# A change to a kernel

A Trainium2 kernel in Tile for eight cores. Each change is traced through the code before it is run; then its result is given, and at the end why.

## The inputs

From the reference program:

~~~python
D_MODEL = 1024
BATCH = 1
SEQ = 512
DEPTH = 1
ATTN_HEADS = 8
ATTN_HEAD_DIM = D_MODEL // 16
ATTN_WIDTH = ATTN_HEADS * ATTN_HEAD_DIM
RET_HEADS = 4
RET_HEAD_DIM = D_MODEL // 8
RET_WIDTH = RET_HEADS * RET_HEAD_DIM
MIX_WIDTH = ATTN_WIDTH + RET_WIDTH
N_IN_SLICES = 7
MOBA_BLOCK = 256
MOBA_TOPK = 3
Q_BLOCK = 128
RET_CHUNK = 256
REL_BUCKETS = 32
REL_MAX_DIST = 128
ROPE_BASE = 10000.0
N_GROUPS = 4
EXPERTS_PER_GROUP = 8
N_EXPERTS = N_GROUPS * EXPERTS_PER_GROUP
D_EXPERT = D_MODEL // 2
TOP_K_INNER = 2
ALPHA = (2.0 * DEPTH) ** 0.25
BETA = (8.0 * DEPTH) ** -0.25
LN_EPS = 1e-5
kernel_name = "hymba_moba_retnet_hmoe_deepnorm"
_drawn_inputs = setup_float32
def setup_float32(seed: int = 0) -> dict:
    key = jax.random.key(0)
    ks = jax.random.split(key, 16)
    f32 = jnp.float32
    x = jax.random.normal(ks[0], (BATCH, SEQ, D_MODEL), f32)
    w_in = jax.random.normal(ks[1], (DEPTH, D_MODEL, N_IN_SLICES * ATTN_WIDTH), f32) * D_MODEL ** -0.5
    col = jnp.arange(N_IN_SLICES * ATTN_WIDTH) // ATTN_WIDTH
    v_cols = (col == 2) | (col == 5)
    w_in = w_in * jnp.where(v_cols, BETA, 1.0).astype(f32)
    attn_out_gain = 1.0 + 0.02 * jax.random.normal(ks[2], (DEPTH, ATTN_WIDTH), f32)
    rel_bias_table = 0.5 * jax.random.normal(ks[3], (REL_BUCKETS, ATTN_HEADS), f32)
    w_out = jax.random.normal(ks[4], (DEPTH, MIX_WIDTH, D_MODEL), f32) * MIX_WIDTH ** -0.5 * BETA
    ln1_g = 1.0 + 0.02 * jax.random.normal(ks[5], (DEPTH, D_MODEL), f32)
    ln1_b = 0.02 * jax.random.normal(ks[6], (DEPTH, D_MODEL), f32)
    w_router_group = jax.random.normal(ks[7], (DEPTH, D_MODEL, N_GROUPS), f32) * D_MODEL ** -0.5
    b_router_group = 0.01 * jax.random.normal(ks[8], (DEPTH, N_GROUPS), f32)
    w_router_expert = jax.random.normal(ks[9], (DEPTH, D_MODEL, N_EXPERTS), f32) * D_MODEL ** -0.5
    b_router_expert = 0.01 * jax.random.normal(ks[10], (DEPTH, N_EXPERTS), f32)
    w_gate_up = jax.random.normal(ks[11], (DEPTH, N_EXPERTS, D_MODEL, 2 * D_EXPERT), f32) * D_MODEL ** -0.5 * BETA
    w_down = jax.random.normal(ks[12], (DEPTH, N_EXPERTS, D_EXPERT, D_MODEL), f32) * D_EXPERT ** -0.5 * BETA
    ln2_g = 1.0 + 0.02 * jax.random.normal(ks[13], (DEPTH, D_MODEL), f32)
    ln2_b = 0.02 * jax.random.normal(ks[14], (DEPTH, D_MODEL), f32)
    return {"x": x, "w_in": w_in, "attn_out_gain": attn_out_gain, "rel_bias_table": rel_bias_table,
            "w_out": w_out, "ln1_g": ln1_g, "ln1_b": ln1_b, "w_router_group": w_router_group,
            "b_router_group": b_router_group, "w_router_expert": w_router_expert,
            "b_router_expert": b_router_expert, "w_gate_up": w_gate_up, "w_down": w_down,
            "ln2_g": ln2_g, "ln2_b": ln2_b}
def setup_float32(seed=0):
    import zlib
    import numpy as np
    out = dict(_drawn_inputs(seed))
    spreads = {}
    factors = {'attn_out_gain': 23.628,
     'ln1_b': 2.678,
     'b_router_group': 63.271,
     'b_router_expert': 56.269,
     'ln2_g': 7.446,
     'ln2_b': 7.87}
    for name, (base, spread) in spreads.items():
        noise = np.random.default_rng([zlib.crc32(name.encode()), seed]).standard_normal(out[name].shape)
        drawn = base * np.exp(spread * noise) if base else spread * noise
        out[name] = __import__('jax').numpy.asarray(drawn.astype(out[name].dtype))
    for name, factor in factors.items():
        out[name] = (out[name] * factor).astype(out[name].dtype)
    return out
def setup_inputs():
    return {k: jnp.asarray(v).astype(jnp.bfloat16) for k, v in setup_float32(0).items()}
~~~

## The kernel

This version passes the check below. Lines that stand in the diff are not repeated here, as marked.

~~~python
import math
import numpy as np
import ml_dtypes
import concourse.bass as bass
from concourse import mybir
BF = mybir.dt.bfloat16
F32 = mybir.dt.float32
U32 = mybir.dt.uint32
I32 = mybir.dt.int32
ALU = mybir.AluOpType
ACT = mybir.ActivationFunctionType
AX = mybir.AxisListType
ET = mybir.EngineType
GROUPS = [list(range(8))]
ALPHA = 2.0 ** 0.25
# ... lines 16 to 26 stand in the diff
    c["ident"] = np.eye(128, dtype=np.float32).astype(bf)
    c["anti"] = np.eye(128, dtype=np.float32)[::-1].copy().astype(bf)
    half = 64
    inv = 10000.0 ** (-np.arange(half, dtype=np.float64) / half)
    ang = np.arange(512, dtype=np.float64)[None, :] * inv[:, None]
    cos = np.cos(ang)
    sin = np.sin(ang)
    rope = np.zeros((128, 2, 512), np.float64)
    rope[:64, 0] = cos
    rope[64:, 0] = cos
    rope[:64, 1] = sin
# ... lines 38 to 49 stand in the diff
    dist = 255 - np.arange(384)
    n = np.maximum(dist, 0)
    nf = np.maximum(n, 1).astype(np.float32)
    large = 16 + (np.log(nf / np.float32(16)) / np.float32(math.log(128 / 16)) * np.float32(16)).astype(np.int32)
    large = np.minimum(large, 31)
    bucket = np.where(n < 16, n, large)
    oh = np.zeros((32, 384), np.float32)
    oh[bucket, np.arange(384)] += 1.0
    oh[31] -= 1.0
    c["boh"] = oh.astype(bf)
    c["bmask"] = np.where(dist < 0, NEG, 0.0).astype(np.float32)[None, :]
    pair = np.zeros((128, 128), np.float32)
    for a in range(128):
        for b in range(128):
            if a % 64 == b % 64:
                pair[a, b] = 1.0
    c["pair"] = pair
    tri = np.zeros((128, 2, 128), np.float32)
    for a in range(128):
        for b in range(128):
            if a // 64 == b // 64:
                tri[a, 1, b] = 1.0
# ... lines 72 to 78 stand in the diff
    out = outs[0]
    V, S, T, G = nc.vector, nc.scalar, nc.tensor, nc.gpsimd
    cst = {k: nc.inline_tensor(v, name="c_" + k) for k, v in _consts().items()}
    pid = nc.partition_id()
    x = ins["x"][0]
    win = ins["w_in"][0].rearrange("(k p) (s c) -> p k s c", p=128, s=7)
    with tc.sbuf_pool(name="sb", bufs=1) as sb, tc.psum_pool(name="ps", bufs=8) as pp, \
            tc.sbuf_pool(name="wk", bufs=2) as wk:
        def bank(dt=F32):
            n = 512 if dt == F32 else 1024
            return pp.tile([128, n], dt, name="bank", tag="bank")
# ... lines 90 to 162 stand in the diff
        V.tensor_tensor(out=urow[:], in0=pv[0:1, 0:384], in1=bmask[:], op=ALU.add)
        udr = nc.dram_tensor("u_scratch", [1, 384], BF)
        G.dma_start(out=udr[:, :], in_=urow[:])
# ... lines 166 to 171 stand in the diff
            for k in range(8):
                T.transpose(pt[:, 128 * k:128 * k + 128], x4[:, i, 128 * k:128 * k + 128], ident[:])
            src = pt[:].rearrange("p (k t) -> p k t", k=8)
            if i % 2 == 0:
                V.tensor_copy(xT[:, :, 128 * i:128 * i + 128], src)
            else:
                S.copy(xT[:, :, 128 * i:128 * i + 128], src)
        pqk = bank()
        for k in range(8):
            T.matmul(pqk[:], lhsT=wqk[:, k].rearrange("p a b -> p (a b)"), rhs=xT[:, k], start=(k == 0), stop=(k == 7))
        qT = sb.tile([64, 512], BF, name="qT")
        kT = sb.tile([64, 512], BF, name="kT")
        S.mul(qT[:], pqk[0:64, :], 0.125)
        V.tensor_copy(kT[:], pqk[64:128, :])
        vv = sb.tile([128, 4, 128], BF, name="vv")
        snd = sb.tile([128, 4, 192], BF, name="snd")
        th = sb.tile([128, 4, 64], F32, name="th")
        for i in range(4):
            pvv = bank()
            for k in range(8):
                T.matmul(pvv[:, 0:192], lhsT=xT[:, k, 128 * i:128 * i + 128],
                         rhs=wv[:, k].rearrange("p a b -> p (a b)"), start=(k == 0), stop=(k == 7))
            V.tensor_copy(vv[:, i], pvv[:, 0:128])
            S.activation(th[:, i], pvv[:, 128:192], ACT.Tanh, scale=0.5)
            V.tensor_scalar(th[:, i], th[:, i], 0.5, 0.5, op0=ALU.mult, op1=ALU.add)
            V.tensor_tensor(out=snd[:, i, 128:192], in0=th[:, i], in1=pvv[:, 128:192], op=ALU.mult)
        rT = []
        for j in range(2):
# ... lines 200 to 209 stand in the diff
            V.tensor_tensor(out=b[64:128], in0=raw[0:64], in1=rope[0:64, 1], op=ALU.mult)
            V.tensor_tensor(out=r[:], in0=a[:], in1=b[:], op=ALU.add)
            rT.append(r)
        rqT, rkT = rT
        for i in range(4):
            n = 128 * (i + 1)
            ps = bank()
            T.matmul(ps[:, 0:n], lhsT=qT[:, 128 * i:128 * i + 128], rhs=kT[:, 0:n], start=True, stop=False)
            if i == 0:
                T.matmul(ps[:, 0:128], lhsT=anti[:], rhs=toe[:, 128:256], start=False, stop=True)
            else:
                T.matmul(ps[:, n - 256:n], lhsT=anti[:], rhs=toe[:], start=False, stop=True)
            nm = wk.tile([128, 1], F32, name="nm")
            V.tensor_reduce(out=nm[:], in_=ps[:, 0:n], axis=AX.X, op=ALU.max, negate=True)
            pe = wk.tile([128, 512], BF, name="pe")
            rs = wk.tile([128, 1], F32, name="rs")
            S.activation(pe[:, 0:n], ps[:, 0:n], ACT.Exp, bias=nm[:], scale=1.0, accum_out=rs[:])
            V.reciprocal(rs[:], rs[:])
            ptp = bank(BF)
            for j in range(i + 1):
                T.transpose(ptp[:, 128 * j:128 * j + 128], pe[:, 128 * j:128 * j + 128], ident[:])
            pts = wk.tile([128, 512], BF, name="pts")
            V.tensor_copy(pts[:, 0:n], ptp[:, 0:n])
            po = bank()
            for j in range(i + 1):
                T.matmul(po[:, 0:64], lhsT=pts[:, 128 * j:128 * j + 128], rhs=vv[:, j, 0:64], start=(j == 0), stop=(j == i))
            V.tensor_scalar(snd[:, i, 0:64], po[:, 0:64], rs[:], None, op0=ALU.mult)
        sT = []
        for j in range(4):
            n = 512 - 128 * j
            ps = bank()
            T.matmul(ps[:, 0:n], lhsT=rkT[:, 128 * j:128 * j + 128], rhs=rqT[:, 128 * j:512], start=True, stop=True)
            st = sb.tile([128, n], BF, name=f"sT{j}")
            V.scalar_tensor_tensor(out=st[:, 0:128], in0=ps[:, 0:128], scalar=dec[:, j:j + 1], in1=causal[:],
                                   op0=ALU.mult, op1=ALU.mult)
            if n > 128:
                S.activation(st[:, 128:n], ps[:, 128:n], ACT.Copy, scale=dec[:, j:j + 1])
            sT.append(st)
        for i in range(4):
            po = bank()
            for j in range(i + 1):
# ... lines 251 to 263 stand in the diff
        V.tensor_scalar(ssq[:], ssq[:], 1.0 / 512, EPS, op0=ALU.mult, op1=ALU.add)
        G.tensor_tensor(out=ssq[:], in0=ssq[:], in1=mhalf[0:64, 0:1], op=ALU.pow)
# ... lines 266 to 272 stand in the diff
            V.bn_aggr(mv[:, h], st6[:, h])
        rstd = sb.tile([64, 4], F32, name="rstd")
        V.tensor_scalar(rstd[:], mv[:, :, 1], EPS, None, op0=ALU.add)
        G.tensor_tensor(out=rstd[:], in0=rstd[:], in1=mhalf[0:64, :], op=ALU.pow)
        rn = sb.tile([64, 4, 128], F32, name="rn", tag="r_")
        for h in range(4):
            V.tensor_scalar(rn[:, h], retc[:, h], mv[:, h, 0:1], rstd[:, h:h + 1], op0=ALU.subtract, op1=ALU.mult)
        V.tensor_tensor(out=cat[:, 512:1024].rearrange("p (r f) -> p r f", r=8),
                        in0=rn[:].rearrange("p h (r f) -> p (h r) f", r=2), in1=rcv[:, :, 128:192], op=ALU.mult)
        pct = bank(BF)
        for k in range(8):
            T.transpose(pct[:, 64 * k:64 * k + 64], cat[:, 128 * k:128 * k + 128], ident[0:64, 0:64])
        catT = sb.tile([128, 8, 64], BF, name="catT")
        for k in range(4):
            V.tensor_tensor(out=catT[:, k], in0=pct[:, 64 * k:64 * k + 64],
                            in1=gain[:, k:k + 1].to_broadcast([128, 64]), op=ALU.mult)
        S.copy(catT[:, 4:8].rearrange("p k t -> p (k t)"), pct[:, 256:512])
        pm = bank()
        for k in range(8):
            for h in range(2):
                T.matmul(pm[64 * h:64 * h + 64, :], lhsT=catT[:, k], rhs=wo[:, k, 512 * h:512 * h + 512],
                         start=(k == 0), stop=(k == 7))
        def layer_norm(src, add, g, b, tag):
            r = sb.tile([128, 512], F32, name="r_" + tag, tag="r_")
            st = sb.tile([128, 2], F32, name="st_" + tag, tag="st_")
            V.scalar_tensor_tensor(out=r[:], in0=src[:], scalar=ALPHA, in1=add[:], op0=ALU.mult, op1=ALU.add,
                                   accum_out=st[:, 0:1])
            j2 = sb.tile([128, 512], F32, name="j_" + tag, tag="j_")
            S.activation(j2[:], r[:], ACT.Square, accum_out=st[:, 1:2])
            pst = bank()
            T.matmul(pst[:, 0:2], lhsT=pairm[:], rhs=st[:], start=True, stop=True)
            mm = sb.tile([128, 2], F32, name="mm_" + tag, tag="mm_")
            V.tensor_scalar(mm[:], pst[:, 0:2], 1.0 / 1024, None, op0=ALU.mult)
            var = sb.tile([128, 1], F32, name="var_" + tag, tag="var_")
            V.tensor_tensor(out=var[:], in0=mm[:, 0:1], in1=mm[:, 0:1], op=ALU.mult)
            V.scalar_tensor_tensor(out=var[:], in0=mm[:, 1:2], scalar=EPS, in1=var[:], op0=ALU.add, op1=ALU.subtract)
            G.tensor_tensor(out=var[:], in0=var[:], in1=mhalf[:, 0:1], op=ALU.pow)
            V.tensor_scalar(r[:], r[:], mm[:, 0:1], var[:], op0=ALU.subtract, op1=ALU.mult)
            V.tensor_tensor(out=r[:], in0=r[:], in1=g[:], op=ALU.mult)
            o = sb.tile([128, 512], BF, name="o_" + tag)
            V.tensor_tensor(out=o[:], in0=r[:], in1=b[:], op=ALU.add)
            return o
        hb = layer_norm(xown, pm, lnp["ln1_g"], lnp["ln1_b"], "ln1")
        pht = bank(BF)
        for c in range(4):
            T.transpose(pht[:, 128 * c:128 * c + 128], hb[:, 128 * c:128 * c + 128], ident[:])
        hT = sb.tile([128, 4, 128], BF, name="hT")
        V.tensor_copy(hT[:].rearrange("p c t -> p (c t)"), pht[:, 0:512])
        plg = bank()
        for o in range(2):
            for kk in range(8):
                h, c = kk // 4, kk % 4
                T.matmul(plg[64 * o:64 * o + 64, 0:36], lhsT=hT[:, c, 64 * h:64 * h + 64], rhs=wrt[:, kk],
                         start=(kk == 0), stop=(kk == 7))
        lg = sb.tile([128, 40], F32, name="lg")
# ... lines 328 to 335 stand in the diff
        V.max_index(gi8[:], g8[:], lg[:, 0:8])
        gif = sb.tile([128, 1], F32, name="gif")
        V.tensor_copy(gif[:], gi8[:, 0:1])
        ngm = sb.tile([128, 1], F32, name="ngm")
        V.tensor_scalar(ngm[:], g8[:, 0:1], -1.0, None, op0=ALU.mult)
        gex = sb.tile([128, 4], F32, name="gex")
        gsum = sb.tile([128, 1], F32, name="gsum")
        S.activation(gex[:], lg[:, 0:4], ACT.Exp, bias=ngm[:], scale=1.0, accum_out=gsum[:])
        pen = sb.tile([128, 4], F32, name="pen")
        V.tensor_scalar(pen[:], iota32[:, 0:4], gif[:], NEG, op0=ALU.not_equal, op1=ALU.mult)
        el = sb.tile([128, 4, 8], F32, name="el")
        V.tensor_tensor(out=el[:], in0=lg[:, 8:40].rearrange("p (g e) -> p g e", g=4),
                        in1=pen[:].unsqueeze(2).to_broadcast([128, 4, 8]), op=ALU.add)
        e8 = sb.tile([128, 8], F32, name="e8")
        ei8 = sb.tile([128, 8], U32, name="ei8")
        elf = el[:].rearrange("p g e -> p (g e)")
        V.max(e8[:], elf)
        V.max_index(ei8[:], e8[:], elf)
        eif = sb.tile([128, 2], F32, name="eif")
        V.tensor_copy(eif[:], ei8[:, 0:2])
        dd = sb.tile([128, 1], F32, name="dd")
        V.tensor_tensor(out=dd[:], in0=e8[:, 1:2], in1=e8[:, 0:1], op=ALU.subtract)
        ex = sb.tile([128, 1], F32, name="ex")
        S.activation(ex[:], dd[:], ACT.Exp)
        den = sb.tile([128, 1], F32, name="den")
        V.scalar_tensor_tensor(out=den[:], in0=ex[:], scalar=1.0, in1=gsum[:], op0=ALU.add, op1=ALU.mult)
        w1 = sb.tile([128, 1], F32, name="w1")
        V.reciprocal(w1[:], den[:])
        w2 = sb.tile([128, 1], F32, name="w2")
        V.tensor_tensor(out=w2[:], in0=w1[:], in1=ex[:], op=ALU.mult)
        W = sb.tile([128, 32], F32, name="W")
        W2 = sb.tile([128, 32], F32, name="W2")
        V.tensor_scalar(W[:], iota32[:], eif[:, 0:1], w1[:], op0=ALU.is_equal, op1=ALU.mult)
        V.tensor_scalar(W2[:], iota32[:], eif[:, 1:2], w2[:], op0=ALU.is_equal, op1=ALU.mult)
# ... lines 370 to 497 stand in the diff
~~~

## The check

Each version is built for the chip and then run in the instruction-level simulator with its race detector on. The run must end, and the outputs must be finite and agree with the reference within bounds. A version can fail by a data race, a semaphore race, a deadlock, NaN or inf, wrong values, a read of memory that it has not written, or a refusal by the build. The simulator fills memory that was never written with NaN and refuses most reads of bytes that still belong to an earlier tile. Tile gives a tile its slot at its first write; tiles of one tag take their slots in the order in which the code first writes them, while other ready work may be reordered; a deadlock over slots is found when the kernel is built.

## Change 1, to the kernel above

~~~diff
--- before.py
+++ after.py
@@ -16,11 +16,7 @@
 EPS = 1e-5
 NEG = -1.0e30
 def input_shard_spec():
-    eight = ("core_a", "core_b", "hbm")
-    return {
-        "w_gate_up": (None, eight, None, None),
-        "w_down": (None, eight, None, None),
-    }
+    return {}
 def _consts():
     bf = ml_dtypes.bfloat16
     c = {}
@@ -38,12 +34,13 @@
     rope[64:, 1] = -sin
     c["rope"] = rope.astype(np.float32).astype(bf)
     gam = 1.0 - np.exp(np.linspace(math.log(1.0 / 32), math.log(1.0 / 512), 4))
-    dec = np.zeros((8, 128, 8), np.float64)
+    dec = np.zeros((8, 128, 9), np.float64)
     t = np.arange(512).reshape(4, 128)
     for core in range(8):
         g = gam[core // 2]
         dec[core, :, 0:4] = (g ** (-(t - 256.0)) * (128.0 ** -0.5)).T
         dec[core, :, 4:8] = (g ** (t - 256.0)).T
+        dec[core, :, 8] = core
     c["decay"] = dec.astype(np.float32)
     kk = np.arange(128)
     c["causal"] = (kk[None, :] >= kk[:, None]).astype(np.float32).astype(bf)
@@ -72,7 +69,8 @@
                 if a < b:
                     tri[a, 0, b] = 1.0
     c["tri"] = tri.astype(bf)
-    c["iota"] = np.broadcast_to(np.arange(64, dtype=np.float32)[None, :], (128, 64)).copy()
+    c["iota"] = np.broadcast_to(np.arange(32, dtype=np.float32)[None, :], (128, 32)).copy()
+    c["iota1"] = np.broadcast_to(np.arange(1, 129, dtype=np.float32)[None, :], (128, 128)).astype(bf)
     return c
 def kernel(tc, ins, outs):
     nc = tc.nc
@@ -90,73 +88,27 @@
         def bcast(ap, n):
             return bass.AP(ap.tensor, ap.offset, [[0, n], [1, ap.shape[-1]]])
         ident = sb.tile([128, 128], BF, name="ident")
+        tabc = sb.tile([32, 1], BF, name="tabc")
+        def cload(name, shape, dt, eng=None):
+            t = sb.tile(shape, dt, name="k_" + name, tag="k_" + name)
+            (eng or S).dma_start(out=t[:], in_=cst[name][tuple(slice(None) for _ in shape)])
+            return t
+        x4 = sb.tile([128, 4, 1024], BF, name="x4", tag="bigA")
+        nc.sync.dma_start(out=tabc[:], in_=ins["rel_bias_table"][:, bass.ds(pid, 1)])
+        boh = cload("boh", [32, 384], BF)
+        bmask = cload("bmask", [1, 384], F32)
         S.dma_start(out=ident[:], in_=cst["ident"][:, :])
-        x4 = sb.tile([128, 4, 1024], BF, name="x4", tag="bigA")
         for i in range(4):
             S.dma_start(out=x4[:, i], in_=x[128 * i:128 * (i + 1), :])
-        wqk = sb.tile([128, 8, 2, 64], BF, name="wqk")
+        wqk = sb.tile([128, 8, 2, 64], BF, name="wqk", tag="wqk")
         wv = sb.tile([128, 8, 3, 64], BF, name="wv", tag="t4b")
         wr = sb.tile([128, 8, 2, 128], BF, name="wr", tag="t4a")
         for j, s in enumerate((0, 1)):
             nc.sync.dma_start(out=wqk[:, :, j], in_=win[:, :, s, bass.ds(pid * 64, 64)])
-        tabc = sb.tile([32, 1], BF, name="tabc")
-        nc.sync.dma_start(out=tabc[:], in_=ins["rel_bias_table"][:, bass.ds(pid, 1)])
         for j, s in enumerate((2, 5, 6)):
             nc.sync.dma_start(out=wv[:, :, j], in_=win[:, :, s, bass.ds(pid * 64, 64)])
         for j, s in enumerate((3, 4)):
             nc.sync.dma_start(out=wr[:, :, j], in_=win[:, :, s, bass.ds((pid // 2) * 128, 128)])
-        dec = sb.tile([128, 8], F32, name="dec")
-        nc.sync.dma_start(out=dec[:], in_=cst["decay"][bass.ds(pid, 1)].rearrange("o p f -> (o p) f"))
-        def cload(name, shape, dt):
-            t = sb.tile(shape, dt, name="k_" + name)
-            nc.sync.dma_start(out=t[:], in_=cst[name][tuple(slice(None) for _ in shape)])
-            return t
-        boh = cload("boh", [32, 384], BF)
-        bmask = cload("bmask", [1, 384], F32)
-        anti = cload("anti", [128, 128], BF)
-        rope = cload("rope", [128, 2, 512], BF)
-        causal = cload("causal", [128, 128], BF)
-        pairm = cload("pair", [128, 128], F32)
-        tri = cload("tri", [128, 2, 128], BF)
-        iota = cload("iota", [128, 64], F32)
-        wo = sb.tile([128, 8, 1024], BF, name="wo")
-        nc.sync.dma_start(out=wo[:], in_=ins["w_out"][0].rearrange("(k p) d -> p k d", p=128))
-        xo = x.rearrange("(i r a) (h f) -> r h a i f", i=4, r=8, h=2)
-        xown = sb.tile([128, 512], BF, name="xown")
-        for h in range(2):
-            nc.sync.dma_start(out=xown[64 * h:64 * h + 64],
-                              in_=xo[bass.ds(pid, 1), h].rearrange("r a i f -> (r a) i f"))
-        gain = sb.tile([128, 4], BF, name="gain")
-        nc.sync.dma_start(out=gain[:], in_=ins["attn_out_gain"][0].rearrange("(k p) -> p k", p=128))
-        lnp = {}
-        for nm in ("ln1_g", "ln1_b", "ln2_g", "ln2_b"):
-            t = sb.tile([128, 512], BF, name="p_" + nm)
-            for h in range(2):
-                nc.sync.dma_start(out=t[64 * h:64 * h + 64],
-                                  in_=bcast(ins[nm][0:1, 512 * h:512 * h + 512], 64))
-            lnp[nm] = t
-        wrt = sb.tile([128, 8, 36], BF, name="wrt")
-        nc.sync.dma_start(out=wrt[:, :, 0:4], in_=ins["w_router_group"][0].rearrange("(k p) e -> p k e", p=128))
-        nc.sync.dma_start(out=wrt[:, :, 4:36], in_=ins["w_router_expert"][0].rearrange("(k p) e -> p k e", p=128))
-        brt = sb.tile([128, 36], BF, name="brt")
-        nc.sync.dma_start(out=brt[:, 0:4], in_=bcast(ins["b_router_group"][0:1, :], 128))
-        nc.sync.dma_start(out=brt[:, 4:36], in_=bcast(ins["b_router_expert"][0:1, :], 128))
-        gu = [sb.tile([128, 8, 1024], BF, name=f"gu{e}") for e in range(4)]
-        dn = [sb.tile([128, 4, 1024], BF, name=f"dn{e}") for e in range(4)]
-        chain = []
-        def paced(o, i):
-            d = nc.sync.dma_start(out=o, in_=i)
-            if len(chain) >= 2:
-                tc.add_manual_dep(d.ins, chain[-2].ins.name,
-                                  mybir.DependencyInfo(mybir.DependencyClass.Sync, mybir.DependencyReason.DATA),
-                                  reason="pace")
-            chain.append(d)
-        for e in range(4):
-            wg = ins["w_gate_up"][0, e].rearrange("(k p) f -> p k f", p=128)
-            wd = ins["w_down"][0, e].rearrange("(k p) f -> p k f", p=128)
-            paced(gu[e][:, 0:4], wg[:, 0:4])
-            paced(gu[e][:, 4:8], wg[:, 4:8])
-            paced(dn[e][:], wd)
         pv = bank()
         T.matmul(pv[0:1, 0:384], lhsT=tabc[:], rhs=boh[:], start=True, stop=True)
         urow = sb.tile([1, 384], BF, name="urow")
@@ -166,6 +118,57 @@
         toe = sb.tile([128, 256], BF, name="toe")
         base = udr[:, :]
         G.dma_start(out=toe[:], in_=bass.AP(base.tensor, base.offset, [[1, 128], [1, 256]]))
+        anti = cload("anti", [128, 128], BF)
+        rope = cload("rope", [128, 2, 512], BF)
+        causal = cload("causal", [128, 128], BF)
+        dec = sb.tile([128, 9], F32, name="dec")
+        nc.sync.dma_start(out=dec[:], in_=cst["decay"][bass.ds(pid, 1)].rearrange("o p f -> (o p) f"))
+        chain = []
+        def paced(o, i, depth=3):
+            d = nc.sync.dma_start(out=o, in_=i)
+            if len(chain) >= depth:
+                tc.add_manual_dep(d.ins, chain[-depth].ins.name,
+                                  mybir.DependencyInfo(mybir.DependencyClass.Sync, mybir.DependencyReason.DATA),
+                                  reason="pace")
+            chain.append(d)
+        wo = sb.tile([128, 8, 1024], BF, name="wo", tag="big16")
+        wov = ins["w_out"][0].rearrange("(k p) d -> p k d", p=128)
+        for q in range(4):
+            paced(wo[:, 2 * q:2 * q + 2], wov[:, 2 * q:2 * q + 2])
+        xo = x.rearrange("(i r a) (h f) -> r h a i f", i=4, r=8, h=2)
+        xown = sb.tile([128, 512], BF, name="xown")
+        for h in range(2):
+            nc.sync.dma_start(out=xown[64 * h:64 * h + 64],
+                              in_=xo[bass.ds(pid, 1), h].rearrange("r a i f -> (r a) i f"))
+        gain = sb.tile([128, 4], BF, name="gain")
+        G.dma_start(out=gain[:], in_=ins["attn_out_gain"][0].rearrange("(k p) -> p k", p=128))
+        lnp = {}
+        for nm in ("ln1_g", "ln1_b", "ln2_g", "ln2_b"):
+            t = sb.tile([128, 512], BF, name="p_" + nm)
+            for h in range(2):
+                G.dma_start(out=t[64 * h:64 * h + 64], in_=bcast(ins[nm][0:1, 512 * h:512 * h + 512], 64))
+            lnp[nm] = t
+        wrt = sb.tile([128, 8, 36], BF, name="wrt")
+        G.dma_start(out=wrt[:, :, 0:4], in_=ins["w_router_group"][0].rearrange("(k p) e -> p k e", p=128))
+        G.dma_start(out=wrt[:, :, 4:36], in_=ins["w_router_expert"][0].rearrange("(k p) e -> p k e", p=128))
+        brt = sb.tile([128, 36], BF, name="brt")
+        G.dma_start(out=brt[:, 0:4], in_=bcast(ins["b_router_group"][0:1, :], 128))
+        G.dma_start(out=brt[:, 4:36], in_=bcast(ins["b_router_expert"][0:1, :], 128))
+        pairm = cload("pair", [128, 128], F32, nc.sync)
+        tri = cload("tri", [128, 2, 128], BF, nc.sync)
+        iota = cload("iota", [128, 32], F32, nc.sync)
+        iota1 = cload("iota1", [128, 128], BF, nc.sync)
+        gu = [sb.tile([128, 8, 1024], BF, name=f"gu{e}") for e in range(4)]
+        dn = [sb.tile([128, 4, 1024], BF, name=f"dn{e}") for e in range(4)]
+        def load_expert(g, d, idx):
+            wg = ins["w_gate_up"][0, bass.ds(idx, 1)].rearrange("o (k p) f -> p (o k) f", p=128)
+            wd = ins["w_down"][0, bass.ds(idx, 1)].rearrange("o (k p) f -> p (o k) f", p=128)
+            for q in range(4):
+                paced(g[:, 2 * q:2 * q + 2], wg[:, 2 * q:2 * q + 2])
+            for q in range(2):
+                paced(d[:, 2 * q:2 * q + 2], wd[:, 2 * q:2 * q + 2])
+        for e in range(4):
+            load_expert(gu[e], dn[e], pid * 4 + e)
         xT = sb.tile([128, 8, 512], BF, name="xT", tag="bigB")
         for i in range(4):
             pt = bank(BF)
@@ -200,10 +203,10 @@
             pr = bank()
             for k in range(8):
                 T.matmul(pr[:], lhsT=wr[:, k, j], rhs=xT[:, k], start=(k == 0), stop=(k == 7))
-            raw = sb.tile([128, 512], BF, name=f"raw{j}", tag="raw")
+            raw = wk.tile([128, 512], BF, name="pe")
             S.copy(raw[:], pr[:])
-            a = sb.tile([128, 512], BF, name=f"ra{j}", tag="ra")
-            b = sb.tile([128, 512], BF, name=f"rb{j}", tag="rb")
+            a = wk.tile([128, 512], BF, name="pts")
+            b = wk.tile([128, 512], BF, name="hid")
             r = sb.tile([128, 512], BF, name=f"rT{j}")
             V.tensor_tensor(out=a[:], in0=raw[:], in1=rope[:, 0], op=ALU.mult)
             V.tensor_tensor(out=b[0:64], in0=raw[64:128], in1=rope[64:128, 1], op=ALU.mult)
@@ -251,13 +254,13 @@
                 T.matmul(po[:, 0:64], lhsT=sT[j][:, 128 * (i - j):128 * (i - j) + 128], rhs=vv[:, j, 64:128],
                          start=(j == 0), stop=(j == i))
             V.tensor_scalar(snd[:, i, 64:128], po[:, 0:64], dec[:, 4 + i:5 + i], None, op0=ALU.mult)
-        rcv = sb.tile([64, 8, 192], BF, name="rcv")
+        rcv = sb.tile([64, 8, 192], BF, name="rcv", tag="t4b")
         with tc.collective(replica_groups=GROUPS, shared_outs=[rcv[:]], sems=1) as cc:
             inc = cc.remote_dma_broadcast_einops(rcv[:], snd[:], remote_sem=cc.sems[0], rearrange="R (S a) i f -> S (a i) R f")
             cc.wait_inc(cc.sems[0], inc, acquire=[rcv[:]])
         mhalf = sb.tile([128, 4], F32, name="mhalf")
         G.memset(mhalf[:], -0.5)
-        cat = sb.tile([64, 1024], BF, name="cat")
+        cat = sb.tile([64, 1024], BF, name="cat", tag="t4a")
         junk = sb.tile([64, 512], F32, name="junk", tag="j_")
         ssq = sb.tile([64, 1], F32, name="ssq")
         S.activation(junk[:].rearrange("p (r f) -> p r f", r=8), rcv[:, :, 0:64], ACT.Square, accum_out=ssq[:])
@@ -266,7 +269,7 @@
         V.tensor_scalar(cat[:, 0:512].rearrange("p (r f) -> p r f", r=8), rcv[:, :, 0:64], ssq[:], None, op0=ALU.mult)
         mv = sb.tile([64, 4, 2], F32, name="mv")
         st6 = sb.tile([64, 4, 6], F32, name="st6")
-        retc = sb.tile([64, 4, 128], BF, name="retc")
+        retc = sb.tile([64, 4, 128], BF, name="retc", tag="k_rope")
         V.tensor_copy(retc[:].rearrange("p h (r f) -> p (h r) f", r=2), rcv[:, :, 64:128])
         for h in range(4):
             V.bn_stats(st6[:, h], retc[:, h])
@@ -328,8 +331,7 @@
         V.memset(lg[:, 4:8], NEG)
         V.tensor_tensor(out=lg[:, 0:4], in0=plg[:, 0:4], in1=brt[:, 0:4], op=ALU.add)
         V.tensor_tensor(out=lg[:, 8:40], in0=plg[:, 4:36], in1=brt[:, 4:36], op=ALU.add)
-        iota32 = sb.tile([128, 32], F32, name="iota32")
-        V.tensor_copy(iota32[:], iota[:, 0:32])
+        iota32 = iota
         g8 = sb.tile([128, 8], F32, name="g8")
         gi8 = sb.tile([128, 8], U32, name="gi8")
         V.max(g8[:], lg[:, 0:8])
@@ -370,128 +372,207 @@
         V.tensor_tensor(out=W[:], in0=W[:], in1=W2[:], op=ALU.add)
         hall = sb.tile([128, 8, 512], BF, name="hall", tag="bigC")
         wall = sb.tile([128, 8, 4], F32, name="wall")
-        with tc.collective(replica_groups=GROUPS, shared_outs=[hall[:], wall[:]], sems=2) as cc:
+        wev = sb.tile([128, 8, 32], F32, name="wev")
+        with tc.collective(replica_groups=GROUPS, shared_outs=[hall[:], wall[:], wev[:]], sems=3) as cc:
+            i1 = cc.remote_dma_broadcast_einops(wall[:], W[:], remote_sem=cc.sems[1], rearrange="R p (S e) -> S p R e")
+            i2 = cc.remote_dma_broadcast_einops(wev[:], W[:], remote_sem=cc.sems[2], repeat="R p f -> S p R f")
             i0 = cc.remote_dma_broadcast_einops(hall[:], hb[:], remote_sem=cc.sems[0], repeat="R p f -> S p R f")
-            i1 = cc.remote_dma_broadcast_einops(wall[:], W[:], remote_sem=cc.sems[1], rearrange="R p (S e) -> S p R e")
+            cc.wait_inc(cc.sems[1], i1, acquire=[wall[:]])
+            cc.wait_inc(cc.sems[2], i2, acquire=[wev[:]])
             cc.wait_inc(cc.sems[0], i0, acquire=[hall[:]])
-            cc.wait_inc(cc.sems[1], i1, acquire=[wall[:]])
-        M = sb.tile([128, 8, 4], BF, name="M")
-        V.tensor_scalar(M[:], wall[:], 0.0, None, op0=ALU.is_gt)
-        wbf = sb.tile([128, 8, 4], BF, name="wbf")
-        V.tensor_copy(wbf[:], wall[:])
-        Mf = M[:].rearrange("p r e -> p (r e)")
-        ppos = bank()
-        T.matmul(ppos[:, 0:32], lhsT=tri[:, 0], rhs=Mf, start=True, stop=False)
-        for r in range(7):
-            T.matmul(ppos[:, 4 * (r + 1):32].rearrange("p (a e) -> p a e", e=4), lhsT=tri[:, 1],
-                     rhs=M[:, r:r + 1].to_broadcast([128, 7 - r, 4]), start=False, stop=(r == 6))
-        ptot = bank()
-        for r in range(8):
-            T.matmul(ptot[:, 0:4], lhsT=tri[:, 1], rhs=M[:, r], start=(r == 0), stop=(r == 7))
-        posm = sb.tile([128, 8, 4], F32, name="posm")
-        V.tensor_scalar(posm[:], M[:], -1024.0, 1024.0, op0=ALU.mult, op1=ALU.add)
-        V.tensor_tensor(out=posm[:], in0=posm[:], in1=ppos[:, 0:32].rearrange("p (r e) -> p r e", e=4), op=ALU.add)
-        nch = sb.tile([128, 4], F32, name="nch")
-        cnt_i = sb.tile([128, 4], I32, name="cnt_i")
-        V.tensor_scalar(nch[:], ptot[:, 0:4], -1.0, 0.0, op0=ALU.add, op1=ALU.max)
-        V.tensor_copy(cnt_i[:], nch[:])
-        zs = sb.tile([128, 8, 512], BF, name="zs", tag="bigA")
-        def gather_gu(e, pos_e, hid):
-            oh = wk.tile([128, 8, 64], BF, name="oh")
-            V.tensor_tensor(out=oh[:], in0=iota[:].unsqueeze(1).to_broadcast([128, 8, 64]),
-                            in1=pos_e.unsqueeze(2).to_broadcast([128, 8, 64]), op=ALU.is_equal)
+        def positions(w, ne, tag):
+            M = sb.tile([128, 8, ne], BF, name="M" + tag)
+            V.tensor_scalar(M[:], w[:], 0.0, None, op0=ALU.is_gt)
+            ppos = bank()
+            T.matmul(ppos[:, 0:8 * ne], lhsT=tri[:, 0], rhs=M[:].rearrange("p r e -> p (r e)"), start=True, stop=False)
+            for r in range(7):
+                T.matmul(ppos[:, ne * (r + 1):8 * ne].rearrange("p (a e) -> p a e", e=ne), lhsT=tri[:, 1],
+                         rhs=M[:, r:r + 1].to_broadcast([128, 7 - r, ne]), start=False, stop=(r == 6))
+            pos = sb.tile([128, 8, ne], F32, name="pos" + tag)
+            V.scalar_tensor_tensor(out=pos[:], in0=ppos[:, 0:8 * ne].rearrange("p (r e) -> p r e", e=ne), scalar=1.0,
+                                   in1=M[:], op0=ALU.add, op1=ALU.mult)
+            return M, pos
+        _, pos4 = positions(wall, 4, "b")
+        posb = sb.tile([128, 8, 4], BF, name="posb")
+        V.tensor_scalar(posb[:], pos4[:], 200.0, None, op0=ALU.min)
+        wbf = sb.tile([64, 8, 4], BF, name="wbf")
+        V.tensor_copy(wbf[:], wall[0:64])
+        def onehot(pos, w, ne, tag):
+            n = 128 // ne
+            oh = wk.tile([128, 8, ne, n], BF, name="oh")
+            V.tensor_tensor(out=oh[:], in0=iota1[:, 0:n].unsqueeze(1).unsqueeze(1).to_broadcast([128, 8, ne, n]),
+                            in1=pos.unsqueeze(3).to_broadcast([128, 8, ne, n]), op=ALU.is_equal)
+            ohw = wk.tile([64, 8, 128], BF, name="ohw")
+            G.tensor_tensor(out=ohw[:].rearrange("p r (e n) -> p r e n", e=ne), in0=oh[0:64],
+                            in1=w.unsqueeze(3).to_broadcast([64, 8, ne, n]), op=ALU.mult)
+            return oh, ohw
+        def gather(oh):
             pxa, pxb = bank(), bank()
             for c in range(4):
                 for r in range(8):
                     for h, px in ((0, pxa), (1, pxb)):
-                        T.matmul(px[:, 64 * c:64 * c + 64], lhsT=hall[64 * h:64 * h + 64, r, 128 * c:128 * c + 128],
-                                 rhs=oh[64 * h:64 * h + 64, r], start=(r == 0), stop=(r == 7))
-            xt = wk.tile([128, 8, 64], BF, name="xt")
-            S.copy(xt[:, 0:4].rearrange("p k t -> p (k t)"), pxa[:, 0:256])
-            V.tensor_copy(xt[:, 4:8].rearrange("p k t -> p (k t)"), pxb[:, 0:256])
-            pg = bank()
+                        T.matmul(px[:, 128 * c:128 * c + 128], lhsT=hall[64 * h:64 * h + 64, r, 128 * c:128 * c + 128],
+                                 rhs=oh[64 * h:64 * h + 64, r].rearrange("p e n -> p (e n)"),
+                                 start=(r == 0), stop=(r == 7))
+            xt = wk.tile([128, 8, 128], BF, name="xt")
+            S.copy(xt[:, 0:4].rearrange("p k t -> p (k t)"), pxa[:])
+            V.tensor_copy(xt[:, 4:8].rearrange("p k t -> p (k t)"), pxb[:])
+            return xt
+        def scatmat(ohw, sc):
+            psc = bank(BF)
+            for r in range(8):
+                T.transpose(psc[:, 64 * r:64 * r + 64], ohw[:, r], ident[0:64, 0:64])
+            V.tensor_copy(sc, psc[:, 0:512])
+        def gate_up(xt, gs):
+            n = 128 // len(gs)
+            pg, pu = bank(), bank()
             for f in range(8):
-                for k in range(8):
-                    T.matmul(pg[:, 64 * f:64 * f + 64], lhsT=gu[e][:, k, 128 * f:128 * f + 128], rhs=xt[:, k],
-                             start=(k == 0), stop=(k == 7))
-            tg = wk.tile([128, 256], F32, name="tg")
-            S.activation(tg[:], pg[:, 0:256], ACT.Tanh, scale=0.5)
-            t2 = wk.tile([128, 256], F32, name="t2")
-            V.scalar_tensor_tensor(out=t2[:], in0=tg[:], scalar=1.0, in1=pg[:, 0:256], op0=ALU.add, op1=ALU.mult)
-            V.scalar_tensor_tensor(out=hid[:].rearrange("p f t -> p (f t)"), in0=t2[:], scalar=0.5, in1=pg[:, 256:512],
+                p = pg if f < 4 else pu
+                for q, g in enumerate(gs):
+                    o = 128 * (f % 4) + n * q
+                    for k in range(8):
+                        T.matmul(p[:, o:o + n], lhsT=g[:, k, 128 * f:128 * f + 128], rhs=xt[:, k, n * q:n * q + n],
+                                 start=(k == 0), stop=(k == 7))
+            tg = wk.tile([128, 512], F32, name="tg")
+            S.activation(tg[:], pg[:], ACT.Tanh, scale=0.5)
+            t2 = tg
+            V.scalar_tensor_tensor(out=t2[:], in0=tg[:], scalar=1.0, in1=pg[:], op0=ALU.add, op1=ALU.mult)
+            hid = wk.tile([128, 512], BF, name="hid")[:].rearrange("p (f t) -> p f t", f=4)
+            V.scalar_tensor_tensor(out=hid.rearrange("p f t -> p (f t)"), in0=t2[:], scalar=0.5, in1=pu[:],
                                    op0=ALU.mult, op1=ALU.mult)
-            return oh
-        def down(e, hid, oh, y, sc):
-            py = bank()
+            return hid
+        def down(hid, ds_, y):
+            n = 128 // len(ds_)
+            py = [bank(), bank()]
             for f in range(4):
                 for h in range(2):
-                    T.matmul(py[64 * h:64 * h + 64, :], lhsT=hid[:, f], rhs=dn[e][:, f, 512 * h:512 * h + 512],
-                             start=(f == 0), stop=(f == 3))
-            pw = bank()
-            for h in range(2):
-                for r in range(8):
-                    T.matmul(pw[64 * h:64 * h + 64, 0:1], lhsT=oh[0:64, r], rhs=wbf[0:64, r, e:e + 1],
-                             start=(r == 0), stop=(r == 7))
-            ws = wk.tile([128, 1], F32, name="ws")
-            V.tensor_copy(ws[:], pw[:, 0:1])
-            S.activation(y, py[:], ACT.Copy, scale=ws[:])
-            psc = bank(BF)
-            for h in range(2):
-                for r in range(8):
-                    T.transpose(psc[64 * h:64 * h + 64, 64 * r:64 * r + 64], oh[0:64, r], ident[0:64, 0:64])
-            V.tensor_copy(sc, psc[:, 0:512])
-        yall = sb.tile([128, 4, 512], BF, name="yall", tag="t4a")
-        scall = sb.tile([128, 4, 512], BF, name="scall", tag="t4b")
-        ys, scs = [], []
-        for e in range(4):
-            hid = wk.tile([128, 4, 64], BF, name="hid")
-            oh = gather_gu(e, posm[:, :, e], hid)
-            y, sc = yall[:, e], scall[:, e]
-            down(e, hid, oh, y, sc)
-            ys.append(y)
-            scs.append(sc)
-        def scatter(ylist, slist, accumulate):
+                    for q, d in enumerate(ds_):
+                        T.matmul(py[h][n * q:n * q + n, :], lhsT=hid[:, f, n * q:n * q + n],
+                                 rhs=d[:, f, 512 * h:512 * h + 512], start=(f == 0), stop=(f == 3))
+            S.copy(y[:, 0:512], py[0][:])
+            V.tensor_copy(y[:, 512:1024], py[1][:])
+        zsa = sb.tile([128, 2, 8, 256], BF, name="zsa", tag="bigA")
+        zs = [zsa[:, q] for q in range(2)]
+        def scatter(units, q, accumulate):
             for r in range(8):
-                pz = [bank(), bank()]
-                for h in range(2):
-                    for q in range(len(ylist)):
-                        T.matmul(pz[h][64 * h:64 * h + 64, :], lhsT=slist[q][64 * h:64 * h + 64, 64 * r:64 * r + 64],
-                                 rhs=ylist[q][64 * h:64 * h + 64, :], start=(q == 0), stop=(q == len(ylist) - 1))
-                for h in range(2):
-                    o = zs[64 * h:64 * h + 64, r]
-                    i = pz[h][64 * h:64 * h + 64, :]
-                    if accumulate:
-                        V.tensor_tensor(out=o, in0=i, in1=o, op=ALU.add)
-                    elif h == 0:
-                        V.tensor_copy(o, i)
-                    else:
-                        S.copy(o, i)
-        scatter(ys, scs, False)
-        for e in range(4):
-            cnt = nc.values_load(cnt_i[0:1, e:e + 1], min_val=0, max_val=512)
-            pos_x = sb.tile([128, 8], F32, name=f"posx{e}")
-            V.tensor_copy(pos_x[:], posm[:, :, e])
-            with tc.For_i(0, cnt // 64, 1) as it:
-                V.tensor_scalar(pos_x[:], pos_x[:], -64.0, None, op0=ALU.add)
-                hid = wk.tile([128, 4, 64], BF, name="hidx")
-                oh = gather_gu(e, pos_x[:], hid)
-                y = wk.tile([128, 512], BF, name="yx")
-                sc = wk.tile([128, 512], BF, name="scx")
-                down(e, hid, oh, y[:], sc[:])
-                scatter([y], [sc], True)
-        zr = sb.tile([128, 8, 512], BF, name="zr", tag="bigB")
-        with tc.collective(replica_groups=GROUPS, shared_outs=[zr[:]], sems=1) as cc:
-            inc = cc.remote_dma_broadcast_einops(zr[:], zs[:], remote_sem=cc.sems[0], rearrange="R p S f -> S p R f")
-            cc.wait_inc(cc.sems[0], inc, acquire=[zr[:]])
+                pz = bank()
+                for u, (y, sc) in enumerate(units):
+                    for h in range(2):
+                        T.matmul(pz[64 * h:64 * h + 64, 0:256], lhsT=sc[:, 64 * r:64 * r + 64],
+                                 rhs=y[:, 512 * h + 256 * q:512 * h + 256 * q + 256],
+                                 start=(u == 0), stop=(u == len(units) - 1))
+                if accumulate:
+                    V.tensor_tensor(out=zs[q][:, r], in0=pz[:, 0:256], in1=zs[q][:, r], op=ALU.add)
+                elif r % 2 == 0:
+                    V.tensor_copy(zs[q][:, r], pz[:, 0:256])
+                else:
+                    S.copy(zs[q][:, r], pz[:, 0:256])
+        y01 = sb.tile([128, 2, 1024], BF, name="y01", tag="t4a")
+        ys = [y01[:, 0], y01[:, 1], sb.tile([128, 1024], BF, name="y2", tag="wqk")[:]]
+        sc3 = sb.tile([128, 3, 512], BF, name="sc3", tag="t4b")
+        scs = [sc3[:, u] for u in range(3)]
+        Mx, posx = positions(wev, 32, "x")
+        ptot = bank()
+        for r in range(8):
+            T.matmul(ptot[:, 0:32], lhsT=tri[:, 1], rhs=Mx[:, r], start=(r == 0), stop=(r == 7))
+        xc = sb.tile([128, 32], F32, name="xc")
+        V.tensor_scalar(xc[:], ptot[:, 0:32], 64.0, None, op0=ALU.is_gt)
+        for lim in (192.0, 320.0, 448.0):
+            V.scalar_tensor_tensor(out=xc[:], in0=ptot[:, 0:32], scalar=lim, in1=xc[:], op0=ALU.is_gt, op1=ALU.add)
+        ones = sb.tile([128, 32], F32, name="ones")
+        G.memset(ones[:], 1.0)
+        incl = sb.tile([128, 32], F32, name="incl")
+        V.tensor_tensor_scan(incl[:], ones[:], xc[:], 0.0, ALU.mult, ALU.add)
+        toti = sb.tile([128, 1], I32, name="toti")
+        V.tensor_copy(toti[:], incl[:, 31:32])
+        def item(jcol, rd):
+            def t(n, dt=F32):
+                return sb.tile([128, n], dt, name=f"it{rd}_{n}_{len(made)}")
+            made = []
+            def mk(n, dt=F32):
+                v = t(n, dt)
+                made.append(v)
+                return v
+            cmp = mk(32)
+            ej = mk(1)
+            V.tensor_scalar(cmp[:], incl[:], jcol, 0.0, op0=ALU.is_le, op1=ALU.add, accum_out=ej[:])
+            cm2 = mk(32)
+            exj = mk(1)
+            V.scalar_tensor_tensor(out=cm2[:], in0=incl[:], scalar=jcol, in1=xc[:], op0=ALU.is_le, op1=ALU.mult,
+                                   accum_out=exj[:])
+            eji = mk(1, I32)
+            V.tensor_scalar(eji[:], ej[:], 31.0, None, op0=ALU.min)
+            off = mk(1)
+            V.tensor_tensor(out=off[:], in0=jcol, in1=exj[:], op=ALU.subtract)
+            V.tensor_scalar(off[:], off[:], 128.0, 64.0, op0=ALU.mult, op1=ALU.add)
+            sel = mk(32)
+            V.tensor_scalar(sel[:], iota[:], ej[:], None, op0=ALU.is_equal)
+            selb = sel[:].unsqueeze(1).to_broadcast([128, 8, 32])
+            tmp = sb.tile([128, 8, 32], F32, name=f"tmp{rd}", tag="tmp")
+            V.tensor_tensor(out=tmp[:], in0=posx[:], in1=selb, op=ALU.mult)
+            ps = mk(8)
+            V.tensor_reduce(out=ps[:], in_=tmp[:], axis=AX.X, op=ALU.add)
+            pb = sb.tile([128, 8, 1], BF, name=f"pb{rd}")
+            V.tensor_scalar(pb[:].rearrange("p r o -> p (r o)"), ps[:], off[:], 200.0, op0=ALU.subtract, op1=ALU.min)
+            tmw = tmp[0:64]
+            V.tensor_tensor(out=tmw, in0=wev[0:64], in1=sel[0:64].unsqueeze(1).to_broadcast([64, 8, 32]), op=ALU.mult)
+            wx = sb.tile([64, 8], F32, name=f"wx{rd}")
+            V.tensor_reduce(out=wx[:], in_=tmw, axis=AX.X, op=ALU.add)
+            wxb = sb.tile([64, 8, 1], BF, name=f"wxb{rd}")
+            V.tensor_copy(wxb[:].rearrange("p r o -> p (r o)"), wx[:])
+            return eji, pb, wxb
+        gx = sb.tile([128, 8, 1024], BF, name="gx", tag="big16")
+        dx = sb.tile([128, 4, 1024], BF, name="dx", tag="bigB")
+        eji, pbx, wxb = item(dec[:, 8:9], 0)
+        ev = nc.values_load(eji[0:1, 0:1], engines=[ET.SP], min_val=0, max_val=31)
+        load_expert(gx, dx, ev)
+        ohs = [onehot(posb[:, :, 0:2], wbf[:, :, 0:2], 2, "a"), onehot(posb[:, :, 2:4], wbf[:, :, 2:4], 2, "b")]
+        xts = [gather(ohs[0][0]), gather(ohs[1][0])]
+        hids = [gate_up(xts[0], gu[0:2])]
+        scatmat(ohs[0][1], scs[0])
+        scatmat(ohs[1][1], scs[1])
+        ohx, ohwx = onehot(pbx[:], wxb[:], 1, "x")
+        xtx = gather(ohx)
+        down(hids[0], dn[0:2], ys[0])
+        hids.append(gate_up(xts[1], gu[2:4]))
+        scatmat(ohwx, scs[2])
+        down(hids[1], dn[2:4], ys[1])
+        hidx = gate_up(xtx, [gx])
+        down(hidx, [dx], ys[2])
+        units = [(ys[u], scs[u]) for u in range(3)]
+        for q in range(2):
+            scatter(units, q, False)
+        tot = nc.values_load(toti[0:1, 0:1], min_val=0, max_val=16)
+        with tc.If(tot > 8):
+            j2 = sb.tile([128, 1], F32, name="j2")
+            V.tensor_scalar(j2[:], dec[:, 8:9], 8.0, None, op0=ALU.add)
+            eji2, pb2, wxb2 = item(j2[:], 1)
+            ev2 = nc.values_load(eji2[0:1, 0:1], engines=[ET.SP], min_val=0, max_val=31)
+            chain.clear()
+            load_expert(gx, dx, ev2)
+            oh2, ohw2 = onehot(pb2[:], wxb2[:], 1, "y")
+            xt2 = gather(oh2)
+            scatmat(ohw2, scs[2])
+            hid2 = gate_up(xt2, [gx])
+            down(hid2, [dx], ys[2])
+            for q in range(2):
+                scatter([(ys[2], scs[2])], q, True)
+        zra = sb.tile([128, 2, 8, 256], BF, name="zra", tag="bigB")
+        zr = [zra[:, q] for q in range(2)]
         pf = bank()
-        for r in range(8):
-            T.matmul(pf[:], lhsT=ident[:], rhs=zr[:, r], start=(r == 0), stop=(r == 7))
+        with tc.collective(replica_groups=GROUPS, shared_outs=[zra[:]], sems=2) as cc:
+            for q in range(2):
+                inc = cc.remote_dma_broadcast_einops(zr[q], zs[q], remote_sem=cc.sems[q], rearrange="R p S f -> S p R f")
+                cc.wait_inc(cc.sems[q], inc, acquire=[zr[q]])
+        for q in range(2):
+            for r in range(8):
+                T.matmul(pf[:, 256 * q:256 * q + 256], lhsT=ident[:], rhs=zr[q][:, r], start=(r == 0), stop=(r == 7))
         ob = layer_norm(hb, pf, lnp["ln2_g"], lnp["ln2_b"], "ln2")
         fin = sb.tile([128, 8, 512], BF, name="fin", tag="bigC")
         with tc.collective(replica_groups=GROUPS, shared_outs=[fin[:]], sems=1) as cc:
             inc = cc.remote_dma_broadcast_einops(fin[:], ob[:], remote_sem=cc.sems[0], repeat="R p f -> S p R f")
             cc.wait_inc(cc.sems[0], inc, acquire=[fin[:]])
-        ov = out[0].rearrange("(i r a) (h f) -> h r a i f", i=4, r=8, h=2)
+        ov = out[0].rearrange("(i r a) (h f) -> h a i r f", i=4, r=8, h=2)
         for h in range(2):
-            for r in range(8):
-                (nc.sync if r % 2 else nc.scalar).dma_start(out=ov[h, r], in_=fin[64 * h:64 * h + 64, r])
+            (nc.sync if h else nc.scalar).dma_start(
+                out=ov[h], in_=fin[64 * h:64 * h + 64].rearrange("(a i) r f -> a i r f", i=4))
~~~

### Trace

1. Hunks in diff order.
   - `input_shard_spec` is emptied.
   - `dec` grows to 9 columns, with column 8 = core number.
   - `iota` shrinks to 32 columns and a bf16 `iota1` (1..128) is added.
   - The loads are reordered over S, sync and G queues. `wqk` gets tag `wqk`, `wo` gets tag `big16`, and `paced` has depth 3.
   - Experts load through `pid * 4 + e`.
   - The rope temporaries move to the `wk` names `pe`, `pts`, `hid`.
   - `rcv`, `cat`, `retc` take tags `t4b`, `t4a`, `k_rope`.
   - `iota32 = iota`.
   - The routing collective gains `wev` and a third semaphore.
   - The MoE body is rewritten: `positions`, `onehot`, `gather`, `scatmat`, `gate_up`, `down`, `scatter`, `item`, and a `tc.If`. It uses tags `bigA`, `bigB`, `big16`, `t4a`, `t4b`, `wqk`.
   - The return exchange is split in two, and the output DMAs are merged to two.

2. Shard spec and expert index: with no sharding each core sees 32 experts, and `pid * 4 + e` runs from 0 to 31 (core 7, e=3: 31). In bounds.

3. Reused slots with `bufs=1`, sizes per partition.
   - `t4b`: `wv` 8·3·64·2 = 3072, `rcv` 3072, `sc3` 3·512·2 = 3072.
   - `t4a`: `wr` 4096, `cat` 2048, `y01` 4096.
   - `wqk`: 2048 and `y2` 2048. `big16`: 16384 twice.
   - `bigB`: `xT` 8192, `dx` 8192, `zra` 8192. `bigA`: 8192 twice.
   - In each chain the last reader of the old tile precedes the first write of the new one without needing it: `cat` is fully transposed before `y01`, `rcv` is read by the gate multiply before `sc3`, and `wo` is read by `pm` before `gx`. These close.

4. Does `wk` with two slots jam? Ahead of the `If`, `oh` is written as a, b, x. The x tile waits for a, whose readers are its `ohw` multiply and `gather(ohs[0][0])`, both earlier in the code. `xt`: the third gather waits for `gate_up(xts[0], ...)`, which is earlier. `hid`: `hidx` waits for `down(hids[0], ...)`, also earlier. `ohw`: both `scatmat` calls come before `onehot(pbx...)`. No cycle there.

5. PSUM groups. In `gate_up`, `p[:, o:o + n]` has `k` innermost, so each of the eight groups in a bank closes before the next start flag; the Trainium skill's PSUM page says that flag clears bits over the bank and quadrants, not data, so finished columns survive. In `down`, q=0 covers partitions 0-63 and q=1 covers 64-127, so the open groups sit in different quadrants. In `scatter`, h splits the same way. In `gather`, the two row halves go to separate banks `pxa` and `pxb`. Closed.

6. Overflow arithmetic. The thresholds 64, 192, 320, 448 give `xc` = 0 for a count of 64, 1 for 65, and 4 for 512. With 1024 assignments at most 15 items exist (15·65 = 975), so j and j+8 cover them. For a core without an item `ej` = 32, `sel` is zero, and `pb` is negative, which never equals 1..128. Whether `accum_out` of the `op1=ALU.mult` instruction sums is not shown by a printed line; it stays open.

7. Names of the new tiles. Which tag does a tile without `tag=` get? The rope loop settles it, in a line that the change leaves alone: variable `r` holds `name=f"rT{j}"` in the pool `sb` with `bufs=1`, and both `rT0` and `rT1` are read later, at the score matmuls `rkT` against `rqT`. If the Python variable gave the tag, the second would need the slot of the first before the first's only matmul reader could run. The passing kernel builds, so the tag follows the `name` string. The `sT{j}` tiles agree.

8. Applying that to `positions`: it makes `name="M" + tag` and `name="pos" + tag`. The call `_, pos4 = positions(wall, 4, "b")` yields `Mb` and `posb`. The next line is `posb = sb.tile([128, 8, 4], BF, name="posb")`. Do two different tiles carry the name `posb` in `sb`? Yes: `pos4` as [128,8,4] F32, 128 bytes, and the bf16 one of 64 bytes. They share one tag with one slot.

9. Running that tag by hand. `pos4` takes the slot at its first write, the `V.scalar_tensor_tensor(out=pos[:], ...)`. Its release depends on all its accessors, and the sole reader is `V.tensor_scalar(posb[:], pos4[:], 200.0, None, op0=ALU.min)`. That same instruction is the first write of the second `posb`, so it needs the slot, which is free only after `pos4` is released. The release waits for the instruction, and the instruction waits for the release. Nothing else reads or frees `pos4`, and no second slot exists. Reordering cannot help, because the cycle runs through one instruction.

10. Does the second call repeat this? `positions(wev, 32, "x")` makes `Mx` and `posx`; no later tile takes either name, the `item` tiles being `it0_...`, `pb0`, `wx0`, `wxb0`. The other same-name reuses are explicit tags: `tmp` for rd 0 and 1, where the first is consumed before the second. The cycle is confined to `posb`.

11. Remaining places. In the return exchange, `zra` in `bigB` follows the last reads of `dx`, including those in the `If`. `zsa` is not overwritten after its sends. `chain.clear()` keeps the pacing inside the `If` from naming outside DMAs. The merged output view `h a i r f` matches `(a i) r f`. Nothing here comes earlier than the slot cycle.

12. Weighing: the `accum_out` question of step 6 would show only in run values. The `posb` cycle lies in one instruction that every schedule must place, and slots are resolved when the kernel is built. The forecast is a deadlock over the single `posb` slot, found at the build.

Verdict before the run: it deadlocks (chance of passing: 4 in 100).

### Result

The version deadlocked.

~~~text
concourse.bass_interp.DeadlockException: Deadlock detected!
Tile posb_647 (needed by I-648, InstTensorScalarPtr from kernel.py::397) is waiting for a slot of tag 'posb' (without tag= or offset=, a tile's tag is its name) of pool 'sb' (bufs=1); all of that tag's slots are held by posb_645.
Tile zra_1787 (needed by I-1789, InstRemoteDMABroadcastHostgenTriggerAnt from kernel.py::563) is waiting for a slot of tag 'bigB' of pool 'sb' (bufs=1); all of that tag's slots are held by dx_689.
If the tiles on a line above must be live at the same time, raise bufs= for their tag or give some of them another tag.
Core 0, ins I-731, InstTensorTensor from kernel.py::403 deadlocked waiting for instruction I-648, InstTensorScalarPtr from kernel.py::397 to complete in instruction I-731
Core 0, ins I-733, InstTensorTensor from kernel.py::406 deadlocked waiting for instruction I-731, InstTensorTensor from kernel.py::403 to complete in instruction I-733
Core 0, ins I-735, InstTensorTensor from kernel.py::403 deadlocked waiting for instruction I-648, InstTensorScalarPtr from kernel.py::397 to complete in instruction I-735
Core 0, ins I-735, InstTensorTensor from kernel.py::403 deadlocked waiting for instruction I-731, InstTensorTensor from kernel.py::403 to start in instruction I-735
Core 0, ins I-737, InstTensorTensor from kernel.py::406 deadlocked waiting for instruction I-735, InstTensorTensor from kernel.py::403 to complete in instruction I-737
Core 0, ins I-737, InstTensorTensor from kernel.py::406 deadlocked waiting for instruction I-733, InstTensorTensor from kernel.py::406 to start in instruction I-737
Core 0, ins I-740, InstMatmult from kernel.py::414 deadlocked waiting for instruction I-731, InstTensorTensor from kernel.py::403 to complete in instruction I-740
Core 0, ins I-741, InstMatmult from kernel.py::414 deadlocked waiting for instruction I-731, InstTensorTensor from kernel.py::403 to complete in instruction I-741
[cut]
~~~

## Trying a fix

Step 9 found it: I-648, at kernel.py::397, needs slot posb_647 for its output while reading posb_645, the tile `pos4`. The `zra_1787` line follows, since the readers of `dx_689` stand behind I-648. A separate name supplies the missing slot; step 10's check finds no twin.

~~~diff
--- before.py
+++ after.py
@@ -394,5 +394,5 @@
             return M, pos
         _, pos4 = positions(wall, 4, "b")
-        posb = sb.tile([128, 8, 4], BF, name="posb")
+        posb = sb.tile([128, 8, 4], BF, name="posb16")
         V.tensor_scalar(posb[:], pos4[:], 200.0, None, op0=ALU.min)
         wbf = sb.tile([64, 8, 4], BF, name="wbf")
~~~

With name `posb16` the bf16 tile has its own tag, so I-648 can read `pos4` and write its output, and `dx` can then be used and released before `zra`. The cost is 64 bytes per partition. Remaining risks were hidden by the stop: the accumulated output in `item`, the run of the `If` body, and the output DMA whose SBUF view `a i r f` steps partitions in its second dimension. The first two look sound by hand. Chance of passing: 77 in 100.

The patched version read memory that it had not written, or went out of bounds.

~~~text
concourse.bass_interp.WorkerFailure: Worker process crashed during simulation: 1 (exit code 1), 3 (exit code 1), 4 (exit code 1), 5 (exit code 1), 6 (exit code 1), 7 (exit code 1), 8 (exit code 1)
Worker 1 raised ValueError: fin_1828: access pattern [[16384, 16], [512, 32], [1, 512]] at element offset 262144, with 2-byte elements, spans bytes [0, 32768) of each partition, counted from the tensor's first byte there, but the tensor's bytes there are [0, 8192). On trn2 a run past the end does not wrap into the next partition: it lands on whatever is allocated after the tensor in the same one. Keep the access inside the tensor, or allocate one tensor that covers the whole range
(The other workers' errors are in this exception's `raised`, and on stderr.)
~~~

### A second try, on top of the first

The `posb` deadlock is gone; a fault that it hid now shows. The message names `fin_1828`: [16384, 16], [512, 32], [1, 512] at element offset 262144. A row of `fin` is 8·512 = 4096 elements, or 8192 bytes, so the offset is partition 64, h = 1. A step of 16384 is four partitions, and [512, 32] joins `i` and `r` of `"(a i) r f -> a i r f"`: its 32 steps run over 32768 bytes of one partition. The Trainium skill's SBUF page takes partitions from dim 0 alone. The change's merged output DMA set this off, so step 11 is wrong there. A repair must keep the partitions in dim 0. The old loop over `r` does; a merged form with an unsplit source has no printed precedent.

~~~diff
--- before.py
+++ after.py
@@ -573,6 +573,6 @@
             inc = cc.remote_dma_broadcast_einops(fin[:], ob[:], remote_sem=cc.sems[0], repeat="R p f -> S p R f")
             cc.wait_inc(cc.sems[0], inc, acquire=[fin[:]])
-        ov = out[0].rearrange("(i r a) (h f) -> h a i r f", i=4, r=8, h=2)
+        ov = out[0].rearrange("(i r a) (h f) -> h r a i f", i=4, r=8, h=2)
         for h in range(2):
-            (nc.sync if h else nc.scalar).dma_start(
-                out=ov[h], in_=fin[64 * h:64 * h + 64].rearrange("(a i) r f -> a i r f", i=4))
+            for r in range(8):
+                (nc.sync if r % 2 else nc.scalar).dma_start(out=ov[h, r], in_=fin[64 * h:64 * h + 64, r])
~~~

Each source is now 64 partitions in dim 0 and 512 elements in the row, so it stays within the 8192 bytes of `fin`. These lines stood in the passing kernel, and `fin` has the same order there: 16 transfers cover both halves and all eight `r`. No slot or byte is added. The message came from the last instructions, so deadlocks earlier are unlikely; open are the values, with the sum in `item`, and a race that the crash cut off. Chance of passing: 84 in 100.

The patched version passed the check.

The pass shows that both faults are cured for the check, though the output patch had no run of its own apart from the rename; the patched version was not run on a chip. Neither edit adds a wait to the posb path. The patch gives up the merging of the output into two DMAs: 16 are back. The runs shown here do not show that the loop over `r` was needed, rather than a merged form with `fin[64 * h:64 * h + 64]` left unsplit. The load of `xown` is a near precedent that the second try passed over: `xown[64 * h:64 * h + 64]` is left unsplit against the DRAM view `(r a) i f`, though as a destination.

## Why change 1 failed

Two tiles of pool `sb` get one name, the first from the helper's `"pos" + tag`, the second from the caller. The rule is printed in the message: without `tag=` or `offset=`, a tile's tag is its name, and with `bufs=1` a tag has one slot. Before the change no helper built tile names from a suffix for the positions: one `posm` tile held them all.

The second fault has another rule. An SBUF operand of a DMA takes its partitions from dim 0, and later dims step inside the partition's row. The view `"(a i) r f -> a i r f"` makes `i` a non-leading dim that steps whole partitions, so the access leaves the tensor's bytes there. The version before the change sliced `fin[64 * h:64 * h + 64, r]` and did the `a i` split on the DRAM side, where it is harmless. The deadlock had hidden this, since the build had stopped before the output DMA could be simulated.

On a chip. The build stops while the instructions are being ordered, so no program exists and nothing reaches a chip.

The trace in hindsight. The forecast was right, and by the true cause. Step 7 drew the naming rule from `rT{j}`, and steps 8 and 9 found the shared name and ran the cycle.

Step 10 is false in "The other same-name reuses are explicit tags": `raw = wk.tile([128, 512], BF, name="pe")` has no `tag=`, and `pts`, `hid`, `oh`, `ohw` and `xt` also reuse a name without one. They sit in two-slot `wk`, and step 4 had closed several of them.

Step 11 compared shapes only, and so passed over the partition-stepping view of `fin`. The Trainium skill's DMA page says that such a view is mis-addressed, and the first try's run stopped on it.

The pass of the patched version settles step 6's `accum_out` doubt only for that check's inputs.

To carry over. When a helper builds tile names from a suffix, as `"pos" + tag` does, expand every name and look for another tile of that name in the same one-slot pool, above all where one instruction reads the first and makes the first write of the second. For a DMA, check beyond the matching shape that the SBUF side steps partitions in its first dimension alone.
